# A change to a kernel

A Trainium2 kernel in Tile for eight cores. Each change is traced through the code before it is run; then its result is given, and at the end why.

## The inputs

From the reference program:

~~~python
D_MODEL = 1024
BATCH = 1
SEQ = 1024
DEPTH = 2
GRID_W = 64
CTX_LEN = 256
N_MIXERS = 4
ATT_HEADS = 8
ATT_DK = 64
ATT_DV = 2 * ATT_DK
ATT_QK_WIDTH = ATT_HEADS * 2 * ATT_DK
ATT_WIDTH = ATT_HEADS * ATT_DV
Q_BLOCK = 128
ROPE_BASE = 10000.0
CONF_WIDTH = D_MODEL
CONF_KW = 31
SC_WIDTH = D_MODEL
SC_KW = 3
POOL_WIDTH = D_MODEL
POOL_WINDOWS = (2, 4, 8, 16)
POOL_GROUP = POOL_WIDTH // len(POOL_WINDOWS)
DEEPNORM_ALPHA = (2 * DEPTH) ** 0.25
DEEPNORM_BETA = (8 * DEPTH) ** -0.25
LN_EPS = 1e-5
kernel_name = "hybrid_interleaved_diffusion_block"
_drawn_inputs = setup_float32
def setup_float32(seed: int = 0) -> dict:
    key = jax.random.key(0)
    ks = iter(jax.random.split(key, 64))
    nrm = lambda shape, s: jax.random.normal(next(ks), shape, jnp.float32) * s
    nA, nB, nC, nD = (_layers_of_kind(k) for k in range(N_MIXERS))
    D = D_MODEL
    return {
        "x": nrm((BATCH, SEQ, D), 1.0),
        "c": nrm((BATCH, D), 1.0),
        "ctx": nrm((BATCH, CTX_LEN, D), 1.0),
        "c_ctx": nrm((D,), 1.0),
        "mod_w": nrm((DEPTH, D, 3 * D), D ** -0.5),
        "mod_b": nrm((DEPTH, 3 * D), 0.02),
        "ln_g": 1.0 + nrm((DEPTH, D), 0.05),
        "ln_b": nrm((DEPTH, D), 0.02),
        "attn_w_in": nrm((nA, D, 2 * ATT_QK_WIDTH + 2 * ATT_WIDTH), D ** -0.5),
        "attn_w_out": nrm((nA, ATT_WIDTH, D), ATT_WIDTH ** -0.5 * DEEPNORM_BETA),
        "attn_lambda_q1": nrm((nA, ATT_DK), 0.1),
        "attn_lambda_k1": nrm((nA, ATT_DK), 0.1),
        "attn_lambda_q2": nrm((nA, ATT_DK), 0.1),
        "attn_lambda_k2": nrm((nA, ATT_DK), 0.1),
        "attn_subln_g": 1.0 + nrm((nA, ATT_DV), 0.05),
        "conf_w_in": nrm((nB, D, 3 * CONF_WIDTH), D ** -0.5),
        "conf_dw_w": nrm((nB, CONF_KW, CONF_WIDTH), CONF_KW ** -0.5),
        "conf_dw_b": nrm((nB, CONF_WIDTH), 0.02),
        "conf_ln_g": 1.0 + nrm((nB, CONF_WIDTH), 0.05),
        "conf_ln_b": nrm((nB, CONF_WIDTH), 0.02),
        "conf_w_out": nrm((nB, CONF_WIDTH, D), CONF_WIDTH ** -0.5 * DEEPNORM_BETA),
        "sc_w_in": nrm((nC, D, 4 * SC_WIDTH), D ** -0.5),
        "sc_conv_w": nrm((nC, SC_KW, SC_WIDTH), SC_KW ** -0.5),
        "sc_w_out": nrm((nC, SC_WIDTH, D), SC_WIDTH ** -0.5 * DEEPNORM_BETA),
        "pool_w_in": nrm((nD, D, 2 * POOL_WIDTH), D ** -0.5),
        "pool_w_group": nrm((nD, len(POOL_WINDOWS), POOL_GROUP, POOL_GROUP), POOL_GROUP ** -0.5),
        "pool_scale": 1.0 + nrm((nD, POOL_WIDTH), 0.1),
        "pool_w_out": nrm((nD, POOL_WIDTH, D), POOL_WIDTH ** -0.5 * DEEPNORM_BETA),
    }
def setup_float32(seed=0):
    import zlib
    import numpy as np
    out = dict(_drawn_inputs(seed))
    spreads = {}
    factors = {'mod_b': 5.643,
     'attn_lambda_q1': 200.0,
     'attn_lambda_q2': 45.952,
     'attn_lambda_k2': 23.464,
     'attn_subln_g': 8.0,
     'conf_dw_b': 8.0,
     'conf_ln_g': 8.0,
     'conf_ln_b': 29.984}
    for name, (base, spread) in spreads.items():
        noise = np.random.default_rng([zlib.crc32(name.encode()), seed]).standard_normal(out[name].shape)
        drawn = base * np.exp(spread * noise) if base else spread * noise
        out[name] = __import__('jax').numpy.asarray(drawn.astype(out[name].dtype))
    for name, factor in factors.items():
        out[name] = (out[name] * factor).astype(out[name].dtype)
    return out
def setup_inputs():
    return {k: jnp.asarray(v).astype(jnp.bfloat16) for k, v in setup_float32(0).items()}
~~~

## The kernel

This version passes the check below. Lines that stand in the diff are not repeated here, as marked.

~~~python
import math
import numpy as np
# ... lines 3 to 8 stand in the diff
OP = mybir.AluOpType
AX = mybir.AxisListType
G = [list(range(8))]
W8 = ("core_a", "core_b", "hbm")
ALPHA = math.sqrt(2.0)
EPS = 1e-5
def input_shard_spec():
    return {
        "x": (None, W8, None),
        "ctx": (None, W8, None),
        "mod_w": (None, None, W8),
        "mod_b": (None, W8),
        "conf_dw_w": (None, None, W8),
        "conf_dw_b": (None, W8),
    }
def _consts():
    bf = ml_dtypes.bfloat16
    t = np.arange(1024)
    inv = 1.0 / (10000.0 ** (np.arange(0, 32, 2, dtype=np.float32) / 32))
    ar = (t // 64)[:, None] * inv[None]
    ac = (t % 64)[:, None] * inv[None]
    ang = np.concatenate([ar, ar, ac, ac], -1).astype(np.float32)
    cos = np.concatenate([np.cos(ang).T] * 2, 0)
    sin = np.concatenate([np.sin(ang).T] * 2, 0)
    rm = np.zeros((128, 128), np.float32)
    for b in range(0, 128, 32):
        for i in range(16):
            rm[b + 16 + i, b + i] = -1.0
            rm[b + i, b + 16 + i] = 1.0
    e4 = np.zeros((128, 32), np.float32)
    for p in range(128):
        e4[p, p % 32] = 1.0
    msk = np.zeros((128, 4), np.float32)
    sel = np.zeros((128, 8), np.float32)
    for p in range(31):
        msk[p, p % 4] = 0.5
        sel[p, p // 4] = 1.0
    cb = np.concatenate([np.eye(128), rm, e4, msk, sel, np.ones((128, 128))], 1).astype(bf)
    cf = np.concatenate([np.eye(128), np.ones((128, 128))], 1).astype(np.float32)
    return cb, cf, cos.astype(bf), sin.astype(bf)
def kernel(tc, ins, outs):
    nc = tc.nc
    out = outs[0]
    pid = nc.partition_id()
    cbn, cfn, cosn, sinn = _consts()
    d_cb = nc.inline_tensor(cbn, "k_cb")
    d_cf = nc.inline_tensor(cfn, "k_cf")
    d_cos = nc.inline_tensor(cosn, "k_cos")
    d_sin = nc.inline_tensor(sinn, "k_sin")
    with tc.sbuf_pool(name="sb", bufs=1) as sb, tc.sbuf_pool(name="wk", bufs=2) as wk, \
            tc.psum_pool(name="ps", bufs=1) as pp, \
            tc.manual_schedule(engines={mybir.EngineType.PE}):
        def S(shape, dt, name, tag=None):
            return sb.tile(shape, dt, name=name, tag=tag or name)
        def big():
            return pp.tile([128, 1024], F32, name="big", tag="big", bufs=2)
        def av(name):
            return pp.tile([128, 512], F32, name=name, tag="av", bufs=3)
        def misc(shape, dt):
            return pp.tile(shape, dt, name="misc", tag="misc", bufs=1)
        ld = nc.sync.dma_start
        xo = S([128, 1024], BF, "xo")
        co = S([32, 1024], BF, "co")
        crow = S([16, 128], BF, "crow")
        cb = S([128, 428], BF, "cb")
        cf = S([128, 256], F32, "cf")
        warm = S([128, 512], BF, "warm")
        nc.vector.memset(warm[:], 0.0)
        mw0 = S([128, 8, 384], BF, "mw0", "mw")
        mb = S([1, 2, 384], BF, "mb")
        nc.scalar.dma_start(out=crow[0:8, :], in_=ins["c"].rearrange("o (k p) -> (o k) p", p=128))
        nc.scalar.dma_start(out=crow[8:16, :], in_=ins["c_ctx"].rearrange("(k p) -> k p", p=128))
        ld(out=xo[:], in_=ins["x"][0])
        ld(out=cb[:], in_=d_cb[:])
        ld(out=co[:], in_=ins["ctx"][0])
        ld(out=mw0[:], in_=ins["mod_w"][0].rearrange("(k p) n -> p k n", p=128))
        ld(out=mb[:], in_=ins["mod_b"].rearrange("(o l) n -> o l n", o=1))
        wact = S([1, 1], F32, "wact")
        nc.scalar.activation(wact[:], warm[0:1, 0:1], AF.Tanh)
        def fill(n):
            fp_ = pp.tile([128, 512], F32, name="fill", tag="misc", bufs=1)
            for _ in range(n):
                nc.tensor.matmul(fp_[:], lhsT=warm[:, 0:128], rhs=warm[:], start=True, stop=True)
        fill(5)
        wi = ins["attn_w_in"][0].rearrange("(k p) n -> p k n", p=128)
# ... lines 94 to 100 stand in the diff
        msk = cb[0:32, 288:292]
        sel = cb[0:32, 292:300]
        onesb = cb[:, 300:428]
        identf = cf[:, 0:128]
        onesf = cf[:, 128:256]
        mm = nc.tensor.matmul
        negh = S([128, 1], F32, "negh")
        nc.gpsimd.memset(negh[:], -0.5)
# ... lines 109 to 122 stand in the diff
        nc.vector.scalar_tensor_tensor(csl[:], cth[:], 1.0, crow[:], op0=OP.add, op1=OP.mult)
        ctp = misc([128, 16], BF)
        tr(ctp[:], csl[:], cb[0:16, 0:16])
        cT = S([128, 2, 8], BF, "cT")
        nc.vector.tensor_scalar_mul(cT[:].rearrange("p a b -> p (a b)"), ctp[:], 0.5)
        xal = S([128, 4, 8, 2, 160], BF, "xal", "xal")
        xall = [xal[:, j] for j in range(4)]
        def modcol(l, mw):
            mps = misc([128, 3, 2], F32)
            for i in range(3):
                cs = slice(128 * i, 128 * i + 128)
                for k in range(8):
                    mm(mps[:, i, :], lhsT=mw[:, k, cs], rhs=cT[:, :, k], start=(i == 0 and k == 0), stop=False, skip_group_check=True)
                mm(mps[:, i, :], lhsT=mb[0:1, l, cs], rhs=onesb[0:1, 0:2], start=False, stop=True, skip_group_check=True)
# ... lines 137 to 171 stand in the diff
            return sc
        def gate_fold(l, w, mc):
            gc = S([128, 8], F32, f"gatec{l}")
            nc.vector.tensor_scalar_mul(gc[:], mc[:, 16:24, 0], (0.25 if l else 1.0) / ALPHA)
            gd = S([128, 8, 128], BF, f"gated{l}", "gated")
            for k in range(8):
                nc.vector.tensor_scalar_mul(gd[:, k, :], ident, gc[:, k:k + 1])
            gr = S([128, 1024], BF, f"gater{l}", "gater")
            for h in range(2):
# ... lines 181 to 186 stand in the diff
        hx = [S([128, 1024], BF, f"hx{k}") for k in range(8)]
        hc = [S([128, 256], BF, f"hc{k}") for k in range(8)]
        for k in range(8):
            xa = xall[k // 2]
            nc.vector.tensor_scalar(hx[k][:].rearrange("p (r f) -> p r f", r=8), xa[:, :, k % 2, 0:128],
                                    mc0[:, 8 + k, 0:1], mc0[:, k, 0:1], op0=OP.mult, op1=OP.add)
# ... lines 193 to 199 stand in the diff
                        mm(ps[:, 512 * h:512 * h + 512], lhsT=w[:, k, :], rhs=hx[k][:, 512 * h:512 * h + 512],
                           start=(k == 0), stop=(k == 7))
            for k in kk:
                mm(kcps[:, 0:256], lhsT=wa[1][:, k, :], rhs=hc[k][:], start=(k == 0), stop=(k == 7))
        q0 = S([128, 1024], BF, "q0")
        q1 = S([128, 1024], BF, "q1")
        kT = S([128, 1280], BF, "kT")
        nc.gpsimd.memset(q0[64:128, :], 0.0)
        nc.gpsimd.memset(q1[0:64, :], 0.0)
        lq = S([64, 4], BF, "lq")
        for j, n in enumerate(["attn_lambda_q1", "attn_lambda_k1", "attn_lambda_q2", "attn_lambda_k2"]):
            ldl(fence1, out=lq[:, j:j + 1], in_=ins[n].rearrange("o p -> p o"))
        sg = S([128, 128], BF, "sg")
        ldl(fence1, out=sg[:], in_=ins["attn_subln_g"][0].partition_broadcast(128))
        vrow = S([33, 128], BF, "vrow")
        ldl(fence1, out=vrow[0:8, :], in_=ins["conf_ln_g"].rearrange("o (k p) -> (o k) p", p=128))
        ldl(fence1, out=vrow[8:16, :], in_=ins["conf_ln_b"].rearrange("o (k p) -> (o k) p", p=128))
        ldl(fence1, out=vrow[16:24, :], in_=ins["ln_g"][0:1].rearrange("o (k p) -> (o k) p", p=128))
        ldl(fence1, out=vrow[24:32, :], in_=ins["ln_b"][0:1].rearrange("o (k p) -> (o k) p", p=128))
        ldl(fence1, out=vrow[32:33, :], in_=ins["conf_dw_b"][:])
        wcr = S([32, 128], BF, "wcr")
        nc.vector.memset(wcr[:], 0.0)
# ... lines 222 to 242 stand in the diff
                qb = wk.tile([128, 512], BF, name="qb", bufs=4)
                nc.scalar.copy(qb[:], ps[:, 512 * h:512 * h + 512])
                qbs[which, h] = qb
        def rope(which, h):
            sl = slice(512 * h, 512 * h + 512)
            qb = qbs[which, h]
            rq = av("rq")
            mm(rq[:], lhsT=rm, rhs=qb[:], start=True, stop=True)
            t1 = wk.tile([128, 512], BF, name="t1")
            t2 = wk.tile([128, 512], BF, name="t2")
            nc.vector.tensor_mul(t1[:], qb[:], cos[:, sl])
            nc.vector.tensor_mul(t2[:], rq[:], sin[:, sl])
            if which == "q":
                nc.vector.tensor_add(q0[0:64, sl], t1[0:64, :], t2[0:64, :])
                nc.vector.tensor_add(q1[64:128, sl], t1[64:128, :], t2[64:128, :])
            else:
                nc.vector.tensor_add(kT[:, sl], t1[:], t2[:])
        nc.scalar.copy(kT[:, 1024:1280], kcps[:, 0:256])
        vt = S([128, 10, 129], BF, "vt")
# ... lines 262 to 267 stand in the diff
            for i in range(2):
                t = 2 * p + i
                for k in range(8):
                    mm(ps[:, 256 * i:256 * i + 256], lhsT=hx[k][:, 128 * t:128 * t + 128], rhs=wvz[:, k, :],
                       start=(k == 0), stop=(k == 7))
            pv = ps[:].rearrange("p (a b) -> p a b", a=2)
            nc.vector.tensor_copy(vt[:, 2 * p:2 * p + 2, 0:128], pv[:, :, 0:128])
            th = wk.tile([128, 2, 128], F32, name="th", tag="th")
            nc.scalar.activation(th[:], pv[:, :, 128:256], AF.Tanh, scale=0.5)
            nc.vector.scalar_tensor_tensor(gz[:, 2 * p:2 * p + 2, :], th[:], 1.0, pv[:, :, 128:256],
                                           op0=OP.add, op1=OP.mult)
        rope("q", 1)
        ps = av("vc")
        for i in range(2):
            for k in range(8):
                mm(ps[:, 128 * i:128 * i + 128], lhsT=hc[k][:, 128 * i:128 * i + 128], rhs=wvz[:, k, 0:128],
                   start=(k == 0), stop=(k == 7))
        nc.vector.tensor_copy(vt[:, 8:10, 0:128], ps[:, 0:256].rearrange("p (a b) -> p a b", a=2))
# ... lines 286 to 291 stand in the diff
            nc.vector.tensor_mul(lpf[:, 0:1], lq[:, 0:1], lq[:, 1:2])
            nc.vector.tensor_mul(lpf[:, 1:2], lq[:, 2:3], lq[:, 3:4])
            lps = misc([128, 2], F32)
            mm(lps[:], lhsT=onesf[0:64, :], rhs=lpf[:], start=True, stop=True)
            le = S([128, 2], F32, "le")
            nc.scalar.activation(le[:], lps[:], AF.Exp)
# ... lines 298 to 308 stand in the diff
            tr(vps[:], vrow[:], cb[0:33, 0:33])
            vcol = S([128, 33], F32, "vcol")
            nc.vector.tensor_copy(vcol[:], vps[:])
            acol = S([128, 8], F32, "acol")
            bcol = S([128, 8], F32, "bcol")
            nc.vector.tensor_mul(acol[:], vcol[:, 16:24], mc1[:, 8:16, 0])
            nc.vector.tensor_mul(bcol[:], vcol[:, 24:32], mc1[:, 8:16, 0])
            nc.vector.tensor_add(bcol[:], bcol[:], mc1[:, 0:8, 0])
            W["mc1"], W["vcol"], W["acol"], W["bcol"] = mc1, vcol, acol, bcol
        def prep_conv():
            wrep = S([32, 4, 4, 32], BF, "wrep")
            nc.gpsimd.tensor_tensor(out=wrep[:], in0=wcr[:].rearrange("p (g c) -> p g c", g=4).unsqueeze(2).to_broadcast([32, 4, 4, 32]),
                                    in1=msk.unsqueeze(1).unsqueeze(3).to_broadcast([32, 4, 4, 32]), op=OP.mult)
            wps = misc([128, 32], F32)
            for g in range(4):
                mm(wps[:, 8 * g:8 * g + 8], lhsT=wrep[:, g].rearrange("p s c -> p (s c)"), rhs=sel, start=True, stop=True)
            wcol = S([128, 32], BF, "wcol")
            nc.vector.tensor_copy(wcol[:], wps[:])
            w4 = S([128, 32, 32], BF, "w4")
            nc.gpsimd.tensor_tensor(out=w4[:], in0=wcol[:].unsqueeze(2).to_broadcast([128, 32, 32]),
                                    in1=e4.unsqueeze(1).to_broadcast([128, 32, 32]), op=OP.mult)
            u4 = S([128, 4, 1056], BF, "u4", "mw")
# ... lines 331 to 338 stand in the diff
            accs = [av(f"acc{b}") for b in range(3)]
            def slot(i):
                return accs[i // 3][:, 129 * (i % 3):129 * (i % 3) + 129]
            pts = {}
            def score(kt):
                sp = big()
                ks = slice(128 * kt, 128 * kt + 128)
                mm(sp[:, 0:512], lhsT=kT[:, ks], rhs=q0[:, qs], start=True, stop=True)
                mm(sp[:, 512:1024], lhsT=kT[:, ks], rhs=q1[:, qs], start=True, stop=True)
                p = wk.tile([128, 1024], BF, name="pexp", bufs=4)
                nc.scalar.activation(p[:], sp[:], AF.Exp, scale=0.125)
                pts[kt] = p
            score(0)
            for kt in range(10):
                if kt < 9:
                    score(kt + 1)
                if (qh, kt) in hooks:
                    hooks[qh, kt]()
                p = pts[kt]
                for i in range(8):
                    mm(slot(i), lhsT=p[:, 512 * (i % 2) + 128 * (i // 2):512 * (i % 2) + 128 * (i // 2) + 128],
                       rhs=vt[:, kt, :], start=(kt == 0 and i % 3 == 0), stop=(kt == 9), skip_group_check=True)
            if qh == 0:
                asb = S([128, 9, 129], F32, "asb")
                for b in range(3):
                    nb = 3 if b < 2 else 2
                    (nc.scalar.copy if b == 1 else nc.vector.tensor_copy)(
                        asb[:, 3 * b:3 * b + nb, :], accs[b][:, 0:129 * nb].rearrange("p (a c) -> p a c", c=129))
                def slot(i):
                    return asb[:, i, :]
            lr = S([128, 8], F32, f"lr{qh}")
            for b in range(3):
                nb = 3 if b < 2 else 2
                src = asb[:, 3 * b:3 * b + nb, :] if qh == 0 else accs[b][:, 0:129 * nb].rearrange("p (a c) -> p a c", c=129)
                nc.vector.reciprocal(lr[:, 3 * b:3 * b + nb], src[:, :, 128])
            lm = S([128, 4], F32, f"lm{qh}")
            nc.vector.tensor_scalar_mul(lm[:], lr[:].rearrange("p (a b) -> p a b", b=2)[:, :, 1], W["nlam"][:])
            o = S([128, 4, 128], F32, f"o{qh}")
            for i in range(4):
                t0 = wk.tile([128, 128], F32, name="t0")
                if qh == 0:
                    nc.vector.tensor_scalar_mul(t0[:], slot(2 * i)[:, 0:128], lr[:, 2 * i:2 * i + 1])
                else:
                    nc.scalar.activation(t0[:], slot(2 * i)[:, 0:128], AF.Copy, scale=lr[:, 2 * i:2 * i + 1])
                nc.vector.scalar_tensor_tensor(o[:, i, :], slot(2 * i + 1)[:, 0:128], lm[:, i:i + 1], t0[:],
                                               op0=OP.mult, op1=OP.add)
# ... lines 385 to 394 stand in the diff
                nc.vector.scalar_tensor_tensor(y[:], o[:, i, :], rs[:, i:i + 1], gz[:, 4 * qh + i, :],
                                               op0=OP.mult, op1=OP.mult)
                tr(tp[:, i, :], y[:], ident)
            nc.vector.tensor_copy(yT[:, 4 * qh:4 * qh + 4, :], tp[:])
# ... lines 399 to 436 stand in the diff
            ga = av("ga")
            gg = av("gg")
            for dst, base in ((gg, 1024), (ga, 0)):
                for i in range(4):
                    c0 = base + 128 * (4 * j + i)
                    for k in range(8):
                        mm(dst[:, 128 * i:128 * i + 128], lhsT=wc[k][:, c0:c0 + 128], rhs=h1[k][:], start=(k == 0), stop=(k == 7))
            th = wk.tile([128, 512], F32, name="thg", tag="th")
            nc.scalar.activation(th[:], gg[:], AF.Tanh, scale=0.5)
            nc.vector.scalar_tensor_tensor(uT[:, 4 * j:4 * j + 4, :].rearrange("p a b -> p (a b)"), th[:], 1.0, ga[:],
                                           op0=OP.add, op1=OP.mult)
        with tc.collective(replica_groups=G, shared_outs=[u4[:]], sems=1) as cc:
            n = 0
            for s in range(4):
                dst = u4[32 * s:32 * s + 32, :, 15 - s:15 - s + 1024].rearrange("c g (R f) -> c g R f", R=8)
                n += cc.remote_dma_broadcast_einops(dst, uT[:], remote_sem=cc.sems[0],
                                                    rearrange="R (g c) S f -> S c g R f", sizes={"g": 4})
            cc.wait_inc(cc.sems[0], n, acquire=[u4[:]])
        zs = S([128, 8, 128], BF, "zs", "hx3")
        for j in range(2):
            gg = av("zz")
            for i in range(4):
                c0 = 2048 + 128 * (4 * j + i)
                for k in range(8):
                    mm(gg[:, 128 * i:128 * i + 128], lhsT=wc[k][:, c0:c0 + 128], rhs=h1[k][:], start=(k == 0), stop=(k == 7))
            th = wk.tile([128, 512], F32, name="thz", tag="th")
            nc.scalar.activation(th[:], gg[:], AF.Tanh, scale=0.5)
            nc.vector.scalar_tensor_tensor(zs[:, 4 * j:4 * j + 4, :].rearrange("p a b -> p (a b)"), th[:], 1.0, gg[:],
                                           op0=OP.add, op1=OP.mult)
# ... lines 466 to 508 stand in the diff
            nc.vector.tensor_add(n1[:, sl, :], n1[:, sl, :], bst[:, 1:2, :].to_broadcast([128, 4, 128]))
            for k in range(4 * h, 4 * h + 4):
                nc.vector.tensor_scalar(n1[:, k, :], n1[:, k, :], vcol[:, k:k + 1], vcol[:, 8 + k:9 + k], op0=OP.mult, op1=OP.add)
            nc.scalar.activation(thv[:, sl, :], n1[:, sl, :], AF.Tanh, scale=0.5)
# ... lines 513 to 533 stand in the diff
~~~

## The check

Each version is built for the chip and then run in the instruction-level simulator with its race detector on. The run must end, and the outputs must be finite and agree with the reference within bounds. A version can fail by a data race, a semaphore race, a deadlock, NaN or inf, wrong values, a read of memory that it has not written, or a refusal by the build. The simulator fills memory that was never written with NaN and refuses most reads of bytes that still belong to an earlier tile. Tile gives a tile its slot at its first write; tiles of one tag take their slots in the order in which the code first writes them, while other ready work may be reordered; a deadlock over slots is found when the kernel is built.

## Change 1, to the kernel above

~~~diff
--- before.py
+++ after.py
@@ -3,6 +3,7 @@
 import ml_dtypes
 import concourse.bass as bass
 from concourse import mybir
+from concourse.libnrt import logical_to_physical_core_id, get_dma_mask_from_physical
 BF = mybir.dt.bfloat16
 F32 = mybir.dt.float32
 AF = mybir.ActivationFunctionType
@@ -94,7 +95,7 @@
         wvz = S([128, 8, 256], BF, "wvz")
         wa = [S([128, 8, 128], BF, f"wa{j}") for j in range(2)]
         ld(out=wa[0][:], in_=wi[:, :, bass.ds(pid * 128, 128)])
-        ld(out=cf[:], in_=d_cf[:])
+        ld(out=wa[1][:], in_=wi[:, :, bass.ds(pid * 128 + 1024, 128)])
         ident = cb[:, 0:128]
         rm = cb[:, 128:256]
         e4 = cb[:, 256:288]
@@ -109,14 +110,14 @@
         def tr(o, i, idn):
             mm(o, lhsT=i, rhs=idn, start=True, stop=True, is_transpose=True)
         xT = S([128, 8, 160], BF, "xT")
-        for j in range(4):
+        def xtr(j):
             tps = pp.tile([128, 2, 160], BF, name="tps", tag="av", bufs=3)
             for i in range(2):
                 k = 2 * j + i
                 tr(tps[:, i, 0:128], xo[:, 128 * k:128 * k + 128], ident)
                 tr(tps[:, i, 128:160], co[:, 128 * k:128 * k + 128], cb[0:32, 0:32])
             nc.vector.tensor_copy(xT[:, 2 * j:2 * j + 2, :], tps[:])
-        fill(2)
+        xtr(0)
         cth = S([16, 128], F32, "cth")
         nc.scalar.activation(cth[:], crow[:], AF.Tanh, scale=0.5)
         csl = S([16, 128], BF, "csl")
@@ -137,35 +138,36 @@
             col = S([128, 6], F32, f"mcol{l}")
             nc.vector.tensor_copy(col[:].rearrange("p (a b) -> p a b", a=3), mps[:])
             return col
-        fill(3)
+        for j in range(1, 4):
+            xtr(j)
         col0 = modcol(0, mw0)
-        fill(10)
+        fill(5)
         mcr = [S([128, 24, 2], F32, f"modc{l}") for l in range(2)]
         with tc.collective(replica_groups=G, shared_outs=[xal[:], mcr[0][:]], sems=5) as cc:
             def agx(j):
                 return cc.remote_dma_broadcast_einops(xall[j], xT[:, 2 * j:2 * j + 2, :], remote_sem=cc.sems[j],
                                                       repeat="R p k f -> S p R k f")
-            n0, n1 = agx(0), agx(1)
+            n0 = agx(0)
             nr = cc.remote_dma_broadcast_einops(mcr[0][:].rearrange("p (r i) w -> p r (i w)", i=3), col0[:], remote_sem=cc.sems[4], repeat="R p f -> S p R f")
-            n2, n3 = agx(2), agx(3)
+            n1, n2, n3 = agx(1), agx(2), agx(3)
             fence0 = cc.wait_inc(cc.sems[0], n0, acquire=[xall[0]])
+            cc.wait_inc(cc.sems[4], nr, acquire=[mcr[0][:]])
             cc.wait_inc(cc.sems[1], n1, acquire=[xall[1]])
-            cc.wait_inc(cc.sems[4], nr, acquire=[mcr[0][:]])
             cc.wait_inc(cc.sems[2], n2, acquire=[xall[2]])
             fence1 = cc.wait_inc(cc.sems[3], n3, acquire=[xall[3]])
         def after(inst, fence):
             tc.add_manual_dep(inst.ins, fence.ins.name, mybir.DependencyInfo(mybir.DependencyClass.Sync, mybir.DependencyReason.DATA))
         def ldl(fence, **kw):
             after(nc.sync.dma_start(**kw), fence)
-        ldl(fence0, out=wa[1][:], in_=wi[:, :, bass.ds(pid * 128 + 1024, 128)])
         for j in (2, 3):
             ldl(fence1, out=wvz[:, :, 128 * (j - 2):128 * (j - 2) + 128], in_=wi[:, :, bass.ds(pid * 128 + j * 1024, 128)])
+        mw1 = S([128, 8, 384], BF, "mw1", "mw")
+        ldl(fence1, out=mw1[:], in_=ins["mod_w"][1].rearrange("(k p) n -> p k n", p=128))
         cos = S([128, 1024], BF, "cos")
         sin = S([128, 1024], BF, "sin")
         ldl(fence1, out=cos[:], in_=d_cos[:])
         ldl(fence1, out=sin[:], in_=d_sin[:])
-        mw1 = S([128, 8, 384], BF, "mw1", "mw")
-        ldl(fence1, out=mw1[:], in_=ins["mod_w"][1].rearrange("(k p) n -> p k n", p=128))
+        ldl(fence1, out=cf[:], in_=d_cf[:])
         def modcols(l):
             sc = mcr[l]
             nc.vector.tensor_scalar_add(sc[:, 8:16, :], sc[:, 8:16, :], 1.0)
@@ -181,6 +183,8 @@
                 ps = misc([128, 512], F32)
                 mm(ps[:], lhsT=onesb, rhs=gd[:, 4 * h:4 * h + 4, :].rearrange("p a b -> p (a b)"), start=True, stop=True)
                 nc.vector.tensor_copy(gr[:, 512 * h:512 * h + 512], ps[:])
+            if w is None:
+                return gr
             for k in range(8):
                 nc.vector.tensor_mul(w[:, k, :], w[:, k, :], gr[:])
         mc0 = modcols(0)
@@ -193,7 +197,7 @@
             nc.scalar.activation(hc[k][:].rearrange("p (r f) -> p r f", r=8), xa[:, :, k % 2, 128:160], AF.Identity,
                                  scale=mc0[:, 8 + k, 1:2], bias=mc0[:, k, 1:2])
         qps, kps, kcps = big(), big(), av("kcps")
-        for kk in (range(0, 4), range(4, 8)):
+        for kk in (range(0, 2), range(2, 4), range(4, 6), range(6, 8)):
             for ps, w in ((qps, wa[0]), (kps, wa[1])):
                 for k in kk:
                     for h in range(2):
@@ -222,21 +226,6 @@
         ldl(fence1, out=wcr[0:31, :], in_=ins["conf_dw_w"][0])
         wo = S([128, 8, 1024], BF, "wo")
         ldl(fence1, out=wo[:], in_=ins["attn_w_out"][0].rearrange("(k p) n -> p k n", p=128))
-        wco = S([128, 8, 1024], BF, "wco", "xal")
-        ldl(fence1, out=wco[:], in_=ins["conf_w_out"][0].rearrange("(k p) n -> p k n", p=128))
-        wc = []
-        wci = ins["conf_w_in"][0].rearrange("(k p) n -> p k n", p=128)
-        for k in range(8):
-            w = S([128, 3072], BF, f"wc{k}")
-            ldl(fence1, out=w[:], in_=wci[:, k, :])
-            wc.append(w)
-        rowb = []
-        for n in range(2):
-            for nm in ("ln_g", "ln_b"):
-                t = S([128, 1024], BF, f"{nm}{n}")
-                ldl(fence1, out=t[:], in_=ins[nm][n].partition_broadcast(128))
-                rowb.append(t)
-        g0r, b0r, g1r, b1r = rowb
         qbs = {}
         for which, ps in (("q", qps), ("k", kps)):
             for h in range(2):
@@ -262,6 +251,11 @@
         nc.gpsimd.memset(vt[:, :, 128:129], 1.0)
         gz = S([128, 8, 128], F32, "gz")
         for p in range(4):
+            if p == 2:
+                col1 = modcol(1, mw1)
+                with tc.collective(replica_groups=G, shared_outs=[mcr[1][:]], sems=1) as cc:
+                    n = cc.remote_dma_broadcast_einops(mcr[1][:].rearrange("p (r i) w -> p r (i w)", i=3), col1[:], remote_sem=cc.sems[0], repeat="R p f -> S p R f")
+                    fence2 = cc.wait_inc(cc.sems[0], n, acquire=[mcr[1][:]])
             if p:
                 rope("qkk"[p - 1], (0, 0, 1)[p - 1])
             ps = av("vz")
@@ -286,6 +280,19 @@
         sg4 = S([128, 128], F32, "sg4")
         nc.vector.tensor_scalar_mul(sg4[:], sg[:], 0.4)
         nc.gpsimd.tensor_tensor(out=gz[:], in0=gz[:], in1=sg4[:].unsqueeze(1).to_broadcast([128, 8, 128]), op=OP.mult)
+        wco = S([128, 8, 1024], BF, "wco", "xal")
+        ldl(fence2, out=wco[:], in_=ins["conf_w_out"][0].rearrange("(k p) n -> p k n", p=128))
+        wc = []
+        wci = ins["conf_w_in"][0].rearrange("(k p) n -> p k n", p=128)
+        for k in range(8):
+            w = S([128, 3072], BF, f"wc{k}")
+            ldl(fence2, out=w[:], in_=wci[:, k, :])
+            wc.append(w)
+        rowb = []
+        for nm in ("ln_g", "ln_b"):
+            t = S([128, 1024], BF, f"{nm}0")
+            ldl(fence2, out=t[:], in_=ins[nm][0].partition_broadcast(128))
+            rowb.append(t)
         W = {}
         def prep_lambda():
             lpf = S([64, 2], F32, "lpf")
@@ -298,11 +305,6 @@
             nlam = S([128, 1], F32, "nlam")
             nc.vector.scalar_tensor_tensor(nlam[:], le[:, 1:2], -0.2, le[:, 0:1], op0=OP.add, op1=OP.subtract)
             W["nlam"] = nlam
-        def prep_mod1():
-            col1 = modcol(1, mw1)
-            with tc.collective(replica_groups=G, shared_outs=[mcr[1][:]], sems=1) as cc:
-                n = cc.remote_dma_broadcast_einops(mcr[1][:].rearrange("p (r i) w -> p r (i w)", i=3), col1[:], remote_sem=cc.sems[0], repeat="R p f -> S p R f")
-                cc.wait_inc(cc.sems[0], n, acquire=[mcr[1][:]])
         def prep_vec():
             mc1 = modcols(1)
             vps = misc([128, 33], BF)
@@ -331,8 +333,8 @@
             nc.gpsimd.memset(u4[:, :, 0:16], 0.0)
             nc.gpsimd.memset(u4[:, :, 1036:1056], 0.0)
             W["w4"], W["u4"] = w4, u4
-        hooks = {(0, 1): prep_lambda, (0, 3): prep_mod1, (0, 5): prep_conv, (0, 7): lambda: gate_fold(0, wo, mc0),
-                 (1, 4): prep_vec, (1, 6): lambda: gate_fold(1, wco, W["mc1"])}
+        hooks = {(0, 1): prep_lambda, (0, 5): prep_conv, (0, 7): lambda: gate_fold(0, wo, mc0),
+                 (1, 4): prep_vec, (1, 6): lambda: W.update(gr1=gate_fold(1, None, W["mc1"]))}
         yT = S([128, 8, 128], BF, "yT")
         for qh in range(2):
             qs = slice(512 * qh, 512 * qh + 512)
@@ -385,10 +387,17 @@
             ss = S([128, 4], F32, f"ss{qh}")
             for i in range(4):
                 jk = wk.tile([128, 128], F32, name="jk")
-                nc.scalar.activation(jk[:], o[:, i, :], AF.Square, accum_out=ss[:, i:i + 1])
-            nc.vector.tensor_scalar(ss[:], ss[:], 1.0 / 128, EPS, op0=OP.mult, op1=OP.add)
+                if qh == 0:
+                    nc.scalar.activation(jk[:], o[:, i, :], AF.Square, accum_out=ss[:, i:i + 1])
+                else:
+                    nc.vector.scalar_tensor_tensor(jk[:], o[:, i, :], 1.0 / 128, o[:, i, :], op0=OP.mult, op1=OP.mult,
+                                                   accum_out=ss[:, i:i + 1])
             rs = S([128, 4], F32, f"rs{qh}")
-            nc.gpsimd.tensor_tensor(out=rs[:], in0=ss[:], in1=negh[:].to_broadcast([128, 4]), op=OP.pow)
+            if qh == 0:
+                nc.vector.tensor_scalar_mul(ss[:], ss[:], 1.0 / 128)
+            nc.gpsimd.tensor_scalar(rs[:], ss[:], EPS, -0.5, op0=OP.add, op1=OP.pow)
+            if qh == 1:
+                fill(16)
             tp = misc([128, 4, 128], BF)
             for i in range(4):
                 y = wk.tile([128, 128], BF, name="y")
@@ -399,38 +408,51 @@
         yA = S([128, 8, 128], BF, "yA")
         with tc.collective(replica_groups=G, shared_outs=[yA[:]], sems=1) as cc:
             n = cc.remote_dma_broadcast_einops(yA[:], yT[:], remote_sem=cc.sems[0], rearrange="R p S f -> S p R f")
-            cc.wait_inc(cc.sems[0], n, acquire=[yA[:]])
+            fence3 = cc.wait_inc(cc.sems[0], n, acquire=[yA[:]])
         vcol, acol, bcol, w4, u4 = W["vcol"], W["acol"], W["bcol"], W["w4"], W["u4"]
-        def ln_stats(ps, nm):
-            st = S([128, 2, 6], F32, "st" + nm)
-            for h in range(2):
-                nc.vector.bn_stats(st[:, h, :], ps[:, 512 * h:512 * h + 512])
-            mv = S([128, 2], F32, "mv" + nm)
-            nc.vector.bn_aggr(mv[:], st[:])
-            rstd = S([128, 1], F32, "rstd" + nm)
-            ve = S([128, 1], F32, "ve" + nm)
-            nc.vector.tensor_scalar_add(ve[:], mv[:, 1:2], EPS / (ALPHA * ALPHA))
-            nc.gpsimd.tensor_tensor(out=rstd[:], in0=ve[:], in1=negh[:], op=OP.pow)
-            return mv, rstd
+        g0r, b0r = rowb
+        g1r = S([128, 1024], BF, "ln_g1", "cos")
+        b1r = S([128, 1024], BF, "ln_b1", "sin")
+        ldl(fence3, out=g1r[:], in_=ins["ln_g"][1].partition_broadcast(128))
+        ldl(fence3, out=b1r[:], in_=ins["ln_b"][1].partition_broadcast(128))
+        for k in range(8):
+            nc.vector.tensor_mul(wco[:, k, :], wco[:, k, :], W["gr1"][:])
         xp = big()
         for h in range(2):
             sl = slice(512 * h, 512 * h + 512)
             mm(xp[:, sl], lhsT=ident, rhs=xo[:, sl], start=True, stop=False)
+        fill(5)
+        st0 = S([128, 2, 6], F32, "st0")
+        for h in range(2):
+            sl = slice(512 * h, 512 * h + 512)
             for k in range(8):
                 mm(xp[:, sl], lhsT=yA[:, k, :], rhs=wo[:, k, sl], start=False, stop=(k == 7))
-        mv, rstd = ln_stats(xp, "0")
-        xn = S([128, 1024], BF, "xn", "hx0")
-        for h in range(2):
-            sl = slice(512 * h, 512 * h + 512)
-            nc.vector.tensor_scalar(xn[:, sl], xp[:, sl], mv[:, 0:1], rstd[:], op0=OP.subtract, op1=OP.mult)
+            nc.vector.bn_stats(st0[:, h, :], xp[:, sl])
+        fill(8)
+        mv0 = S([128, 2], F32, "mv0")
+        nc.vector.bn_aggr(mv0[:], st0[:])
+        rst0 = S([128, 1], F32, "rst0")
+        nc.gpsimd.tensor_scalar(rst0[:], mv0[:, 1:2], EPS / (ALPHA * ALPHA), -0.5, op0=OP.add, op1=OP.pow)
+        nmu0 = S([128, 1], F32, "nmu0")
+        nc.vector.tensor_scalar_mul(nmu0[:], mv0[:, 0:1], -1.0)
+        xc = S([128, 1024], BF, "xc", "hx0")
+        nc.scalar.activation(xc[:, 0:512], xp[:, 0:512], AF.Identity, bias=nmu0[:])
+        nc.vector.tensor_scalar(xc[:, 512:1024], xp[:, 512:1024], mv0[:, 0:1], None, op0=OP.subtract)
+        dg0 = S([128, 128], BF, "dg0")
+        nc.vector.tensor_scalar_mul(dg0[:], ident, rst0[:])
         h1 = [S([128, 128], BF, f"h1_{k}") for k in range(8)]
-        tp = pp.tile([128, 8, 128], BF, name="tp1", tag="av", bufs=3)
+        tp = big()
         for k in range(8):
-            tr(tp[:, k, :], xn[:, 128 * k:128 * k + 128], ident)
+            mm(tp[:, 128 * k:128 * k + 128], lhsT=xc[:, 128 * k:128 * k + 128], rhs=dg0[:], start=True, stop=True)
         for k in range(8):
-            nc.vector.tensor_scalar(h1[k][:], tp[:, k, :], acol[:, k:k + 1], bcol[:, k:k + 1], op0=OP.mult, op1=OP.add)
+            src = tp[:, 128 * k:128 * k + 128]
+            if k % 3 == 2:
+                nc.scalar.activation(h1[k][:], src, AF.Identity, scale=acol[:, k:k + 1], bias=bcol[:, k:k + 1])
+            else:
+                nc.vector.tensor_scalar(h1[k][:], src, acol[:, k:k + 1], bcol[:, k:k + 1], op0=OP.mult, op1=OP.add)
         x1 = S([128, 1024], BF, "x1", "hx1")
-        nc.gpsimd.tensor_tensor(out=x1[:], in0=xn[:], in1=g0r[:], op=OP.mult)
+        nc.scalar.activation(x1[:], xc[:], AF.Copy, scale=rst0[:])
+        nc.gpsimd.tensor_tensor(out=x1[:], in0=x1[:], in1=g0r[:], op=OP.mult)
         nc.gpsimd.tensor_tensor(out=x1[:], in0=x1[:], in1=b0r[:], op=OP.add)
         uT = S([128, 8, 128], BF, "uT", "hx2")
         for j in range(2):
@@ -466,43 +488,54 @@
         cv = S([128, 8, 128], BF, "cv", "hx4")
         for h in range(2):
             cps = av("conv")
+            if h == 0:
+                sq = S([128, 8, 128], BF, "sq", "hx6")
             for j in range(8):
                 for g in range(4):
                     mm(cps[32 * g:32 * g + 32, :], lhsT=w4[:, 8 * g + j, :], rhs=u4[:, g, 512 * h + 4 * j:512 * h + 4 * j + 512],
                        start=(j == 0), stop=(j == 7), tile_position=(0, 32 * g), skip_group_check=True)
-            nc.scalar.activation(cv[:, 4 * h:4 * h + 4, :].rearrange("p a b -> p (a b)"), cps[:], AF.Identity,
+            nc.vector.tensor_scalar(cv[:, 4 * h:4 * h + 4, :].rearrange("p a b -> p (a b)"), cps[:], vcol[:, 32:33], None,
+                                    op0=OP.add)
+            nc.scalar.activation(sq[:, 4 * h:4 * h + 4, :].rearrange("p a b -> p (a b)"), cps[:], AF.Square,
                                  bias=vcol[:, 32:33])
+        stp = misc([128, 8, 2], F32)
+        for k in range(8):
+            for a, src in enumerate((cv, sq)):
+                mm(stp[:, k, a:a + 1], lhsT=src[:, k, :], rhs=onesb[:, 0:1], start=(k == 0 and a == 0), stop=True,
+                   skip_group_check=True)
+        stl = S([128, 8, 2], F32, "stl")
+        nc.vector.tensor_copy(stl[:], stp[:])
+        fill(10)
         ct = S([128, 8, 128], BF, "ct", "hx5")
-        with tc.collective(replica_groups=G, shared_outs=[ct[:]], sems=1) as cc:
+        sta = S([128, 8, 2], F32, "sta")
+        with tc.collective(replica_groups=G, shared_outs=[ct[:], sta[:]], sems=2) as cc:
             n = cc.remote_dma_broadcast_einops(ct[:], cv[:], remote_sem=cc.sems[0], rearrange="R p S f -> S p R f")
+            n2 = cc.remote_dma_broadcast_einops(sta[:], stl[:], remote_sem=cc.sems[1], rearrange="R p S f -> S p R f")
+            cc.wait_inc(cc.sems[1], n2, acquire=[sta[:]])
             cc.wait_inc(cc.sems[0], n, acquire=[ct[:]])
-        sq = S([128, 8, 128], BF, "sq", "hx6")
-        nc.vector.tensor_mul(sq[:], ct[:], ct[:])
-        stp = misc([128, 2], F32)
-        for a, src in enumerate((ct, sq)):
-            for k in range(8):
-                mm(stp[:, a:a + 1], lhsT=src[:, k, :], rhs=onesb[:, 0:1], start=(a == 0 and k == 0), stop=(k == 7),
-                   skip_group_check=True)
         me = S([128, 2], F32, "me")
-        nc.vector.tensor_scalar_mul(me[:], stp[:], 1.0 / 1024)
+        nc.vector.tensor_reduce(me[:], sta[:].rearrange("p r a -> p a r"), axis=AX.X, op=OP.add)
         nm2 = S([128, 1], F32, "nm2")
-        nc.vector.scalar_tensor_tensor(nm2[:], me[:, 0:1], -1.0, me[:, 0:1], op0=OP.mult, op1=OP.mult)
+        nc.vector.scalar_tensor_tensor(nm2[:], me[:, 0:1], -1.0 / 1024 / 1024, me[:, 0:1], op0=OP.mult, op1=OP.mult)
         va = S([128, 1], F32, "va")
-        nc.vector.tensor_scalar(va[:], nm2[:], me[:, 1:2], EPS, op0=OP.add, op1=OP.add)
+        nc.vector.scalar_tensor_tensor(va[:], me[:, 1:2], 1.0 / 1024, nm2[:], op0=OP.mult, op1=OP.add)
         rst = S([128, 2], F32, "rst")
-        nc.gpsimd.tensor_tensor(out=rst[:, 0:1], in0=va[:], in1=negh[:], op=OP.pow)
-        nc.vector.scalar_tensor_tensor(rst[:, 1:2], me[:, 0:1], -1.0, rst[:, 0:1], op0=OP.mult, op1=OP.mult)
-        dg = S([128, 2, 128], F32, "dg")
+        nc.gpsimd.tensor_scalar(rst[:, 0:1], va[:], EPS, -0.5, op0=OP.add, op1=OP.pow)
+        nc.vector.scalar_tensor_tensor(rst[:, 1:2], me[:, 0:1], -1.0 / 1024, rst[:, 0:1], op0=OP.mult, op1=OP.mult)
+        bps = misc([128, 256], F32)
         for a in range(2):
-            nc.vector.tensor_scalar_mul(dg[:, a, :], identf, rst[:, a:a + 1])
-        bps = misc([128, 256], F32)
-        mm(bps[:], lhsT=onesf, rhs=dg[:].rearrange("p a b -> p (a b)"), start=True, stop=True)
+            mm(bps[:, 128 * a:128 * a + 128], lhsT=rst[:, a:a + 1].to_broadcast([128, 128]), rhs=identf, start=(a == 0),
+               stop=True, skip_group_check=True)
         bst = S([128, 2, 128], BF, "bst")
         nc.vector.tensor_copy(bst[:].rearrange("p a b -> p (a b)"), bps[:])
         y2 = S([128, 8, 128], BF, "y2", "hx7")
         n1 = S([128, 8, 128], BF, "n1", "q0")
         thv = S([128, 8, 128], F32, "thv", "gz")
         fp = big()
+        for h in range(2):
+            sl = slice(512 * h, 512 * h + 512)
+            mm(fp[:, sl], lhsT=ident, rhs=x1[:, sl], start=True, stop=False)
+        fill(6)
         for h in range(2):
             sl = slice(4 * h, 4 * h + 4)
             nc.vector.tensor_mul(n1[:, sl, :], ct[:, sl, :], bst[:, 0:1, :].to_broadcast([128, 4, 128]))
@@ -513,21 +546,48 @@
             t3 = wk.tile([128, 4, 128], BF, name="t3")
             nc.vector.tensor_mul(t3[:], n1[:, sl, :], zs[:, sl, :])
             nc.vector.scalar_tensor_tensor(y2[:, sl, :], thv[:, sl, :], 1.0, t3[:], op0=OP.add, op1=OP.mult)
+        for kk in (range(4), range(4, 8)):
+            for h in range(2):
+                sl = slice(512 * h, 512 * h + 512)
+                for k in kk:
+                    mm(fp[:, sl], lhsT=y2[:, k, :], rhs=wco[:, k, sl], start=False, stop=(k == 7))
+        st1 = S([128, 2, 6], F32, "st1")
         for h in range(2):
-            sl = slice(512 * h, 512 * h + 512)
-            mm(fp[:, sl], lhsT=ident, rhs=x1[:, sl], start=True, stop=False)
-            for k in range(8):
-                mm(fp[:, sl], lhsT=y2[:, k, :], rhs=wco[:, k, sl], start=False, stop=(k == 7))
-        mv, rstd = ln_stats(fp, "1")
+            nc.vector.bn_stats(st1[:, h, :], fp[:, 512 * h:512 * h + 512])
+        mv1 = S([128, 2], F32, "mv1")
+        nc.vector.bn_aggr(mv1[:], st1[:])
+        rst1 = S([128, 1], F32, "rst1")
+        nc.gpsimd.tensor_scalar(rst1[:], mv1[:, 1:2], EPS / (ALPHA * ALPHA), -0.5, op0=OP.add, op1=OP.pow)
         xf = S([128, 1024], BF, "xf", "q1")
-        for h in range(2):
-            sl = slice(512 * h, 512 * h + 512)
-            nc.vector.tensor_scalar(xf[:, sl], fp[:, sl], mv[:, 0:1], rstd[:], op0=OP.subtract, op1=OP.mult)
-            nc.vector.tensor_mul(xf[:, sl], xf[:, sl], g1r[:, sl])
-            nc.vector.tensor_add(xf[:, sl], xf[:, sl], b1r[:, sl])
-        fin = S([128, 8, 1024], BF, "fin", "wo")
-        with tc.collective(replica_groups=G, shared_outs=[fin[:]], sems=1) as cc:
-            n = cc.remote_dma_broadcast_einops(fin[:], xf[:], remote_sem=cc.sems[0], repeat="R p f -> S p R f")
-            cc.wait_inc(cc.sems[0], n, acquire=[fin[:]])
-        for r in range(8):
-            [nc.sync, nc.scalar][r % 2].dma_start(out=out[0, 128 * r:128 * r + 128, :], in_=fin[:, r, :])
+        tf = S([128, 512], F32, "tf", "hx2")
+        nc.vector.scalar_tensor_tensor(tf[:], fp[:, 0:512], mv1[:, 0:1], g1r[:, 0:512], op0=OP.subtract, op1=OP.mult)
+        nmr1 = S([128, 1], F32, "nmr1")
+        nc.vector.scalar_tensor_tensor(nmr1[:], mv1[:, 0:1], -1.0, rst1[:], op0=OP.mult, op1=OP.mult)
+        nc.vector.scalar_tensor_tensor(xf[:, 0:512], tf[:], rst1[:], b1r[:, 0:512], op0=OP.mult, op1=OP.add)
+        xh = S([128, 512], BF, "xh", "hx3")
+        nc.scalar.activation(xh[:], fp[:, 512:1024], AF.Identity, scale=rst1[:], bias=nmr1[:])
+        nc.vector.tensor_mul(xh[:], xh[:], g1r[:, 512:1024])
+        nc.vector.tensor_add(xf[:, 512:1024], xh[:], b1r[:, 512:1024])
+        NP = 4
+        CW = 1024 // NP
+        with tc.collective(replica_groups=G, shared_outs=[wo[:]], sems=NP) as cc:
+            for arm in tc.SwitchCoreId([mybir.EngineType.Pool], n=128):
+                me_ = arm.logical % 8
+                base = arm.logical - me_
+                ph = logical_to_physical_core_id(base)
+                msk_ = get_dma_mask_from_physical(int(arm), ph)
+                if me_ == 0:
+                    cc.wait_entry_barrier(synchronizes=[wo[:]])
+                    tot = sum(bin(get_dma_mask_from_physical(logical_to_physical_core_id(base + r), ph)).count("1")
+                              for r in range(1, 8))
+                    for i in range(NP):
+                        cc.wait_inc(cc.sems[i], tot, acquire=[wo[:, :, CW * i:CW * i + CW]])
+                else:
+                    for i in range(NP):
+                        cs = slice(CW * i, CW * i + CW)
+                        cc.remote_dma(wo[:, me_, cs], xf[:, cs], remote_sem=cc.sems[i], pid=ph % 8,
+                                      routing_id=arm.pa.rid, dma_engine_mask=msk_)
+        nc.scalar.dma_start(out=out[0, 0:128, :], in_=xf[:])
+        for i in range(NP):
+            cs = slice(CW * i, CW * i + CW)
+            nc.sync.dma_start(out=out[0, 128:1024, cs].rearrange("(r p) f -> p r f", p=128), in_=wo[:, 1:8, cs])
~~~

### Trace

1. The diff in order.
 - Imports two core-id helpers. `wa[1]` loads up front; `cf` moves behind `fence1`.
 - The `xT` transposes become `xtr(j)`, partly replacing `fill`s (tags `av`, `misc`).
 - First collective: `nr` is sent second and waited on second. `mw1` loads before `cos`/`sin`.
 - `gate_fold` may return `gr`; the q/k loop goes by pairs of k.
 - `modcol(1, mw1)` and its collective move to `p == 2`, giving `fence2`, which gates `wco`, `wc` and the LN rows.
 - qh 1 takes squares on VectorE with `accum_out`; the pow becomes a gpsimd `tensor_scalar`; `fill(16)`.
 - `fence3` gates `g1r`/`b1r` in tags `cos`/`sin`; `wco` is scaled after the `yA` collective.
 - LN0 uses a centred `xc` (tag `hx0`), `dg0`, and a `big` tile for the transposes.
 - Conv statistics are per core, exchanged through `stl`/`sta`; `rst` is broadcast by matmul.
 - Output: LN1 in two halves, then four column pieces are sent to one core's `wo`.

2. Start. Is `cf` read before its later load? `onesf` and `identf` are slices only; the first printed reader is `prep_lambda` at hook (0,1). Tile tracks that read after the DMA write. `csl` uses `cb[0:16, 0:16]`, not `cf`. Each `xtr(j)` fills all 160 columns of two k; j = 0, 1, 3 write `xT` 0:2, 2:4, 6:8. All eight are written before `agx(3)`. Semaphore indices are unchanged: sems[4] for `nr`, sems[0..3] for the x parts, each waited for its own count.

3. PE is manually scheduled, so slots need a check. PSUM holds `big` 2 x 2 banks, `av` 3, `misc` 1: eight banks. Can a `fill` wait on something later on PE? `fill(10)` after `stp` needs `stl`'s copy, which needs only the `stp` matmuls. `fill(6)` follows `bps` and needs the `bst` copy, which needs only `bps`. `fill(16)` follows hook tiles whose readers are earlier work, and `tp` then needs only those fills. `fill(5)` needs the `yT` copy. For `big`: `xp`, `tp`, `fp`; `fp` reuses `xp`'s slot, whose readers are `bn_stats`, the ScalarE `xc` half and the VectorE `xc` half, none waiting on `fp`. No cycle forms.

4. `p == 2`. `mw1` takes tag `mw` after `mw0`, whose reads end in `modcol(0)`; `u4` takes it at hook (0,5), after `modcol(1)`. `mps` uses `misc` and is released by the `col1` copy. `mcr[1]` is received under one semaphore; `prep_vec` at (1,4) reads it later, after the `acquire`. `wco` takes `xal`'s slot; `xal`'s printed readers are the hx/hc modulations, and the release follows them. The loads under `fence2` add no dependency back into that collective. Closed.

5. `gate_fold(1, None, ...)` runs at (1,6), after `prep_vec` sets `W["mc1"]`; the lambda evaluates it then. `gater0`'s last reads are the `wo` multiplies, so `gater1` may take the slot. The `wco` multiply covers k = 0..7 before `y2 @ wco`, so the gate is still applied exactly once.

6. qh 1 squares: in0 × 1/128 × in0, summed into `ss`, is the mean square; qh 0 multiplies by 1/128 separately. Both then get (ss + EPS)^-0.5. Does this `accum_out` sum rather than multiply? The instruction's reduction operator is not printed, and the Trainium skill does not say. This remains a small risk, not a finding.

7. LN0. `tp[f, r] = sum_p xc[p, f]·dg0[p, r]` gives `xc[r, f]·rstd[r]`, the transpose wanted. Each k uses 128 fp32 columns, four to a bank. Does `start=True` at k = 1 destroy k = 0? The Trainium skill's PSUM page says that flag clears bits over the bank, not data, and none of these groups accumulates again. `xp` is started in both banks, then accumulated after `fill(5)`, which writes another bank. The readers of `tp` that write `h1` are on both ScalarE and VectorE in one bank; Tile serializes engines sharing a bank. `x1` is `xc·rstd`, then g and b, as before.

8. `g1r`/`b1r` replace `cos`/`sin`: `rope("k", 1)` at p = 3 and `rope("q", 1)` are the last printed readers, long before. Both sizes are 1024 bf16. `tf` is 512 fp32, 2048 bytes, equal to `hx2`; its predecessor `uT` was sent earlier. `xh` needs 1024 bytes of `hx3` after `zs`'s reads. SBUF falls by two row tiles and `dg`, gaining only small tiles.

9. Statistics. `stp[f, k, a]` sums this core's 128 channels for time block k. One start at (0,0) clears the bank's bits, so the other 15 single matmuls overwrite. `R p S f -> S p R f` delivers block S from each R into `sta[:, R, :]`; reducing over r gives sums over 1024 channels. Then `nm2 = -me0²/1024²`, `va = me1/1024 + nm2`, and `rst[:,1] = -mean·rstd`: right. `cv` and `sq` both read `cps` from two engines; Tile orders that pair. `bps[m, n] = sum_p rst[p, a]·I[p, n] = rst[n, a]`; a = 1 lands on clear bits in other columns and overwrites.

10. LN1. First half: `(fp-mu)·g`, then `·rstd + b`. Second half: `fp·rstd - mu·rstd`, then g and b. Both agree with the old formula.

11. Final gather. Cores 1..7 each send `xf[:, cs]` for cs 0:256, 256:512, ..., 768:1024 into slot `me_`; core 0 waits on sems[i] for `tot`, the sum of mask popcounts for r = 1..7, from the same function and destination as each sender's mask. Could a sender overwrite core 0's `wo` while its matmuls still read it? Core 0 calls `wait_entry_barrier(synchronizes=[wo[:]])`, and `wo` is in `shared_outs`. The send-side wait is inside the collective call and is not printed. Each output DMA reads `wo[:, 1:8, cs]`, covered by the matching `acquire`; rows 0:128 come from `xf`.

12. Do other cores matter? They write their own rows and old, finite `wo` contents into their `out`. That reads no unwritten memory. Whether a check takes core 0's output alone is not printed; the deliberate gather to logical 0 fits that.

13. Forecast: no slot cycle, unwritten read or wrong formula emerges. The riskiest new access is the remote write into core 0's `wo`, closed by the entry barrier on `wo` and the per-piece `wait_inc(cc.sems[i], tot, acquire=...)`. Residual doubts are the accumulator's operator, the send-side barrier and non-root outputs. A pass is more likely.

Verdict before the run: it passes the check (chance of passing: 70 in 100).

### Result

The version was refused by the build.

~~~text
AssertionError: tensor_scalar on nc.gpsimd: op0=add and op1=pow must each be one of bypass, add, subtract, mult, max, min, is_equal, is_gt, is_ge, is_le, is_lt, the Pool engine's TENSOR_SCALAR op set (neuron-cc: NCC_IXCG966 "Instruction engine check failed (Pool)"; a bit-vector op pair is a Vector-engine-only form there, NCC_IBIR766). not_equal and the bit-vector ops run on nc.vector.tensor_scalar; divide, pow, mod and abs_max on neither engine's tensor_scalar
~~~

## Trying a fix

The message refuses a `tensor_scalar` on `nc.gpsimd` with `op0=add` and `op1=pow`: pow is outside the Pool engine's TENSOR_SCALAR op set, and the message says that VectorE's `tensor_scalar` has none either. Change 1 wrote this form at four places, `rs`, `rst0`, `rst[:, 0:1]` and `rst1`; the message does not say which one the build met. The version before computed each with an addition on VectorE and then `nc.gpsimd.tensor_tensor(..., op=OP.pow)` against `negh`, which still holds -0.5. A repair that keeps the power on Pool has to supply the epsilon addition and the power as two instructions, at all four places, or the next one would be refused. Moving the line to `nc.vector` is no cure. The sums can be formed in place in `ss`, `va`, `rst0` and `rst1`, so no tile is added.

~~~diff
--- before.py
+++ after.py
@@ -396,5 +396,6 @@
             if qh == 0:
                 nc.vector.tensor_scalar_mul(ss[:], ss[:], 1.0 / 128)
-            nc.gpsimd.tensor_scalar(rs[:], ss[:], EPS, -0.5, op0=OP.add, op1=OP.pow)
+            nc.vector.tensor_scalar_add(ss[:], ss[:], EPS)
+            nc.gpsimd.tensor_tensor(out=rs[:], in0=ss[:], in1=negh[:].to_broadcast([128, 4]), op=OP.pow)
             if qh == 1:
                 fill(16)
@@ -433,5 +434,6 @@
         nc.vector.bn_aggr(mv0[:], st0[:])
         rst0 = S([128, 1], F32, "rst0")
-        nc.gpsimd.tensor_scalar(rst0[:], mv0[:, 1:2], EPS / (ALPHA * ALPHA), -0.5, op0=OP.add, op1=OP.pow)
+        nc.vector.tensor_scalar_add(rst0[:], mv0[:, 1:2], EPS / (ALPHA * ALPHA))
+        nc.gpsimd.tensor_tensor(out=rst0[:], in0=rst0[:], in1=negh[:], op=OP.pow)
         nmu0 = S([128, 1], F32, "nmu0")
         nc.vector.tensor_scalar_mul(nmu0[:], mv0[:, 0:1], -1.0)
@@ -521,5 +523,6 @@
         nc.vector.scalar_tensor_tensor(va[:], me[:, 1:2], 1.0 / 1024, nm2[:], op0=OP.mult, op1=OP.add)
         rst = S([128, 2], F32, "rst")
-        nc.gpsimd.tensor_scalar(rst[:, 0:1], va[:], EPS, -0.5, op0=OP.add, op1=OP.pow)
+        nc.vector.tensor_scalar_add(va[:], va[:], EPS)
+        nc.gpsimd.tensor_tensor(out=rst[:, 0:1], in0=va[:], in1=negh[:], op=OP.pow)
         nc.vector.scalar_tensor_tensor(rst[:, 1:2], me[:, 0:1], -1.0 / 1024, rst[:, 0:1], op0=OP.mult, op1=OP.mult)
         bps = misc([128, 256], F32)
@@ -558,5 +561,6 @@
         nc.vector.bn_aggr(mv1[:], st1[:])
         rst1 = S([128, 1], F32, "rst1")
-        nc.gpsimd.tensor_scalar(rst1[:], mv1[:, 1:2], EPS / (ALPHA * ALPHA), -0.5, op0=OP.add, op1=OP.pow)
+        nc.vector.tensor_scalar_add(rst1[:], mv1[:, 1:2], EPS / (ALPHA * ALPHA))
+        nc.gpsimd.tensor_tensor(out=rst1[:], in0=rst1[:], in1=negh[:], op=OP.pow)
         xf = S([128, 1024], BF, "xf", "q1")
         tf = S([128, 512], F32, "tf", "hx2")
~~~

All four powers return to the `tensor_tensor` form that the version before built, and each epsilon is added exactly once before its power. No tile, semaphore or PSUM slot is added, and Tile orders the in-place steps. The refusal came during the build, so it may hide a later fault: the `accum_out` of `scalar_tensor_tensor`, the broadcast `lhsT` of `bps`, or the sends into `wo` inside `SwitchCoreId`. Those are untested, yet a pass is somewhat more likely. Chance of passing: 67 in 100.

The patched version passed the check.

The run confirms that this form, at one or more of the four lines, was what the build refused, and that nothing behind it fails the check; the patched version was not run on a chip. The patch cures the fault, since no Pool `tensor_scalar` with `pow` is left at any printed place. It gives up the fused add and power, so each site is two instructions on two engines again. No run tested the four hunks one by one.

## Why change 1 failed

An operation that Pool builds in one instruction form need not be legal in another: the op set belongs to the instruction, and both ops of the pair must be in it. Here `add` is in the set and `pow` is not. The rule comes from the message. What protected these lines before the change was that the power stood alone in a Pool `tensor_tensor`, with the epsilon already added on VectorE. The `rs` call at `qh == 0` comes first in the printed order, so it is the likely one that the build met.

On a chip. The build refuses this version, so no program exists and nothing reaches a chip.

The trace in hindsight. Step 6 went wrong. It wrote "Both then get (ss + EPS)^-0.5", checking the arithmetic and assuming that Pool accepts `pow` in `tensor_scalar`. Step 1 had already listed "the pow becomes a gpsimd `tensor_scalar`", and no later step asked whether that form is legal; steps 7, 9 and 10 passed the other three sites by. The removed lines were the signal: they gave the power to a Pool `tensor_tensor` with a tile memset to -0.5, though a form with an immediate exponent would have been shorter.

Step 6's doubt over `accum_out` did not matter: the patched version keeps those lines and passed.

To carry over. When a change moves or fuses an op into a Pool `tensor_scalar`, check each of its two ops against that instruction's op set, since Pool accepting an op in another instruction, such as pow in `tensor_tensor`, does not carry over.
